# A change to a kernel

A Trainium2 kernel in Tile. Each change is traced through the code before it is run; then its result is given, and at the end why.

## The inputs

From the reference program:

~~~python
D_MODEL = 1024
BATCH = 1
SEQ = 256
DEPTH = 2
HEAD_DIM = 64
CONV_CH = 256
CONV_K = 31
SC_CH = 256
SC_K = 3
SWA_Q_HEADS = 4
SWA_KV_HEADS = 2
WINDOW = 128
BLOCK = 128
FOX_HEADS = 4
N_BUCKETS = 32
MAX_DISTANCE = 128
D_FF = 2816
N_BRANCH = 4
EPS = 1e-6
NEG_INF = -1e30
SWA_COLS = (SWA_Q_HEADS + 2 * SWA_KV_HEADS) * HEAD_DIM
FOX_COLS = 3 * FOX_HEADS * HEAD_DIM + FOX_HEADS
_SIZES = (CONV_CH, CONV_CH,
          SC_CH, SC_CH, SC_CH,
          SWA_Q_HEADS * HEAD_DIM, SWA_KV_HEADS * HEAD_DIM, SWA_KV_HEADS * HEAD_DIM,
          FOX_HEADS * HEAD_DIM, FOX_HEADS * HEAD_DIM, FOX_HEADS * HEAD_DIM, FOX_HEADS,
          N_BRANCH * D_MODEL)
SPLITS = tuple(int(s) for s in np.cumsum(_SIZES)[:-1])
IN_COLS = int(sum(_SIZES))
DEPTH_2 = 4
N_MIXERS = 3
MEM_LEN = 256
DA_HEADS = 8
DA_QK_DIM = 64
DA_V_DIM = 2 * DA_QK_DIM
Q_BLOCK = 128
REL_BUCKETS = 32
REL_MAX_DIST = 128
HG_EXPAND = 128
HG_HEADS = D_MODEL // HG_EXPAND
HG_V_DIM = D_MODEL // HG_HEADS
def setup_inputs(seed=0):
    out = dict(first_inputs(seed))
    for name, value in second_inputs(seed + 1).items():
        if name != "x":
            out[name + "_2"] = value
    return out
def setup_inputs(seed=0):
    import zlib
    import numpy as np
    out = dict(_drawn_inputs(seed))
    spreads = {}
    factors = {'conf_ln_b': 3.394,
     'swa_q_norm': 5.982,
     'swa_k_norm': 6.171,
     'swa_sink': 3.17,
     'fox_q_norm': 4.54,
     'fox_k_norm': 4.076,
     'norm_cross_2': 8.0,
     'norm_ffn_2': 3.164,
     'norm_mem_2': 8.0,
     'norm_final_2': 2.804,
     'da_lk1_2': 4.837,
     'da_lk2_2': 8.0,
     'da_subln_2': 4.53,
     'hg_lower_bounds_2': 6.729,
     'hg_onorm_2': 7.809,
     'sg_vnorm_2': 8.0}
    for name, (base, spread) in spreads.items():
        noise = np.random.default_rng([zlib.crc32(name.encode()), seed]).standard_normal(out[name].shape)
        drawn = base * np.exp(spread * noise) if base else spread * noise
        out[name] = __import__('jax').numpy.asarray(drawn.astype(out[name].dtype))
    for name, factor in factors.items():
        out[name] = (out[name] * factor).astype(out[name].dtype)
    return out
~~~

## The kernel

This version passes the check below. Parts that the changes do not touch are left out, as marked.

~~~python
from contextlib import ExitStack
import concourse.bass as bass
import concourse.tile as tile
from concourse import mybir
from concourse._compat import with_exitstack
F32 = mybir.dt.float32
F32R = mybir.dt.float32r
U32 = mybir.dt.uint32
AF = mybir.ActivationFunctionType
ALU = mybir.AluOpType
AX = mybir.AxisListType
PSUM = bass.MemoryType.PSUM
P = 128
T = 256
D = 1024
NT = 2
# ... lines 17 to 27 left out
for _name, _w in (
    [(f"g_{n}", KT) for n in
     ("ffn1_0", "mix_0", "ffn2_0", "ffn1_1", "mix_1", "ffn2_1",
# ... lines 31 to 36 left out
    + [("hglb", 32), ("honorm", 1), ("sgb", 8)]
# ... lines 38 to 41 left out
BUFS = {"raw": 3, "wh": 5, "wl": 5, "x": 1, "xh": 2, "xl": 2, "oh": 4, "ol": 4, "b4": 14,
        "w2": 6, "ev": 2, "w1": 6, "sm": 24, "ut": 1, "r": 8}
class Norm:
# ... lines 45 to 49 left out
    def prep(self, tok):
        net = self.net
        self.xT[tok] = net.split_T(net.x[tok], None, "acc")
        self.r[tok] = net.rms(net.x[tok])
class Net:
    def __init__(self, ctx, tc, a):
# ... lines 56 to 59 left out
        self.pool = ctx.enter_context(tc.tile_pool(name="sb", bufs=1))
        self.cpool = ctx.enter_context(tc.tile_pool(name="cst", bufs=1))
        self.psum = ctx.enter_context(tc.tile_pool(name="ps", bufs=1, space=PSUM))
# ... lines 63 to 65 left out
    def defer(self, f, passes=1):
        self.later.append([passes, f])
# ... lines 68 to 70 left out
        for e in self.later:
            e[0] -= 1
        for e in due:
            e[1]()
    def flush(self):
        while self.later:
            self.tick()
    def t(self, tag, shape, dt=F32):
        self.n += 1
        return self.pool.tile(list(shape), dt, tag=tag, name=f"{tag}_{self.n}", bufs=BUFS[tag])
    def ps(self, tag):
        self.n += 1
        return self.psum.tile([P, 512], F32, tag=tag, name=f"{tag}_{self.n}",
                              bufs={"lin": 2, "acc": 4, "tr": 1, "at": 1}[tag])
    def c(self, name, shape, dt=F32):
        return self.cpool.tile(list(shape), dt, tag=name, name=name)
    def sm(self, name):
        o, w = _SM[name]
# ... lines 89 to 98 stand in the diff
        self.ones = cst[:, 256:384]
        self.mask_c = cst[:, 384:640]
        self.wf = [self.c(f"wf{l}", [P, KT * 4]) for l in range(L1)]
        for l in range(L1):
            nc.scalar.dma_start(out=self.wf[l], in_=a["w_f"][l])
        self.cm = self.c("cm", [P, 16])
        nc.gpsimd.memset(self.cm, -0.5)
    def rsq(self, ss, n, count):
        nc = self.nc
        m = self.t("sm", [P, n])
        nc.vector.tensor_scalar(out=m, in0=ss, scalar1=1.0 / count, scalar2=EPS, op0=ALU.mult, op1=ALU.add)
        r = self.t("sm", [P, n])
        nc.gpsimd.tensor_tensor(out=r, in0=m, in1=self.cm[:, :n], op=ALU.pow)
        return r
    def rms(self, src):
        nc = self.nc
        junk = self.t("b4", [P, D])
        ss = self.t("sm", [P, 1])
        nc.scalar.activation(out=junk, in_=src, func=AF.Square, accum_out=ss)
        m = self.t("sm", [P, 1])
        nc.vector.tensor_scalar(out=m, in0=ss, scalar1=1.0 / D, scalar2=EPS, op0=ALU.mult, op1=ALU.add)
        r = self.t("r", [P, 1])
        nc.gpsimd.tensor_tensor(out=r, in0=m, in1=self.cm[:, :1], op=ALU.pow)
        return r
    def head_rsq(self, src, nh, dh):
        nc = self.nc
        sq = self.t("w2", [P, nh, dh])
# ... lines 126 to 129 left out
    def tr(self, out, in_):
        self.nc.tensor.transpose(out, in_, self.ident)
    def hl(self, hi, lo, src, scale=None):
        nc = self.nc
        if scale is None:
            nc.scalar.copy(out=hi, in_=src)
            nc.vector.tensor_sub(out=lo, in0=src, in1=hi.bitcast(F32))
        else:
            nc.scalar.activation(out=hi, in_=src, func=AF.Copy if isinstance(scale, float) else AF.Identity,
                                 scale=scale)
            nc.vector.scalar_tensor_tensor(out=lo, in0=src, scalar=scale, in1=hi.bitcast(F32),
                                           op0=ALU.mult, op1=ALU.subtract)
    def split_T(self, src, gain, tag="tr"):
        hi = self.t("xh", [P, KT, P], F32R)
        lo = self.t("xl", [P, KT, P], F32R)
        for half in range(2):
            ps = self.ps(tag)
            for q in range(4):
                k = half * 4 + q
                self.tr(ps[:, q * P : (q + 1) * P], src[:, k * P : (k + 1) * P])
            s = ps.rearrange("p (q t) -> p q t", q=4)
            self.hl(hi[:, half * 4 : half * 4 + 4, :], lo[:, half * 4 : half * 4 + 4, :], s, gain)
        return hi, lo
    def unit(self, src, gain=None):
        nc = self.nc
        raw = self.t("raw", [P, 2048])
        nc.sync.dma_start(out=raw, in_=src)
        out = []
        for h in range(2):
# ... lines 159 to 167 left out
            out.append((hi, lo))
# ... lines 169 to 177 left out
    def lin(self, src, units, evac, extra=None):
        gain = src.gain
        w = [h for j, u in enumerate(units) for h in self.unit(u, None if gain is None else gain[:, 4 * j : 4 * j + 4])]
        for tok in range(NT):
            ps = self.ps("lin")
# ... lines 183 to 198 left out
    def wide(self, lhs, units, acc, tok, first, last, kks=(0, 1)):
# ... lines 200 to 204 left out
    def resid(self, acc, tok, scale):
        nc = self.nc
        for h in range(2):
            xs = self.x[tok][:, h * 512 : (h + 1) * 512]
            nc.vector.scalar_tensor_tensor(out=xs, in0=acc[tok][h], scalar=scale, in1=xs,
                                           op0=ALU.mult, op1=ALU.add)
    def proj(self, lhs, units, nxt, scale=1.0):
        n = units.shape[0]
        acc = [[self.ps("acc") for _ in range(2)] for _ in range(NT)]
        for u in range(n):
            w = self.unit(units[u])
            for tok in range(NT):
                self.wide(lambda kk, tk: lhs(2 * u + kk, tk), w, acc, tok, u == 0, u == n - 1)
                if u == n - 1:
                    self.resid(acc, tok, scale)
                    if nxt is not None:
                        nxt.prep(tok)
    def evac_T(self, ps, out, scale=None, gains=None):
        nc = self.nc
        sb = self.t("ev", [P, 512])
        if scale is None:
            nc.scalar.copy(out=sb, in_=ps)
        else:
            nc.scalar.activation(out=sb, in_=ps, func=AF.Identity, scale=scale)
        def rest():
            pt = self.ps("tr")
            for q in range(4):
                self.tr(pt[:, q * P : (q + 1) * P], sb[:, q * P : (q + 1) * P])
            nc.vector.tensor_copy(out=out, in_=pt.rearrange("p (q t) -> p q t", q=4))
        self.defer(rest)
    def ffn(self, norm, nxt, gu, dn, scale):
# ... lines 236 to 239 left out
        for tok in range(NT):
# ... lines 241 to 244 left out
        def down(c, hT, tok, w, kks=(0, 1)):
# ... lines 246 to 250 left out
        def turn(c, h):
            pt = self.ps("tr")
            for ft in range(2):
                for tok in range(NT):
                    o = (ft * 2 + tok) * P
                    self.tr(pt[:, o : o + P], h[tok][:, ft * P : (ft + 1) * P])
            hi = self.t("oh", [P, 512], F32R)
            lo = self.t("ol", [P, 512], F32R)
            self.hl(hi, lo, pt)
            return c, (hi, lo)
        for c in range(NCH + 1):
            h = [None] * NT
            if c < NCH:
                def evac(tok, ps):
                    s = self.t("w1", [P, 256])
                    nc.scalar.activation(out=s, in_=ps[:, :256], func=AF.Tanh, scale=rh[tok])
# ... lines 267 to 273 left out
            if pend is not None:
# ... lines 275 to 278 left out
                if pc == NCH - 1:
                    for tok in range(NT):
                        down(pc, hT, tok, w)
                        self.resid(acc, tok, scale)
                        if nxt is not None:
                            nxt.prep(tok)
                elif pc == NCH - 2:
                    down(pc, hT, 0, w)
                    down(pc, hT, 1, w, (0,))
                    pend = turn(c, h)
                    down(pc, hT, 1, w, (1,))
                else:
                    down(pc, hT, 0, w)
                    down(pc, hT, 1, w)
                    pend = turn(c, h)
            else:
                pend = turn(c, h)
    def tables(self):
        nc, a = self.nc, self.a
        oh = self.t("b4", [NB, SKEW])
# ... lines 299 to 301 left out
        ps = self.ps("tr")
        nc.tensor.matmul(out=ps[:12, :SKEW], lhsT=rel, rhs=oh, start=True, stop=True)
        row = self.t("b4", [12, SKEW])
# ... lines 305 to 307 left out
        nc.gpsimd.dma_start(out=self.skew, in_=row[:, None, :].broadcast_to((12, P, SKEW)))
    def bias_tile(self, h0):
        nc = self.nc
        b = self.t("b4", [P, 4, 256])
# ... lines 312 to 316 left out
    def mix(self, norm, nxt, l):
# ... lines 318 to 321 left out
        for tok in range(NT):
# ... lines 323 to 327 left out
        def pair():
            return self.t("oh", [P, 2, T], F32R), self.t("ol", [P, 2, T], F32R)
        PAD = 30
        uT = self.t("ut", [P, 2, PAD + T])
        nc.gpsimd.memset(uT[:, :, 0:PAD], 0.0)
        ups = self.ps("at")
        def ev_conv(tok, ps):
            th = self.t("w1", [P, 256])
            nc.scalar.activation(out=th, in_=ps[:, 256:512], func=AF.Tanh, scale=rh[tok])
            ca = self.t("w1", [P, 256])
            nc.scalar.activation(out=ca, in_=ps[:, 0:256], func=AF.Identity, scale=rh[tok])
            u = self.t("w1", [P, 256])
            nc.vector.scalar_tensor_tensor(out=u, in0=th, scalar=1.0, in1=ca, op0=ALU.add, op1=ALU.mult)
            def rest():
                for ct in range(2):
                    self.tr(ups[:, ct * T + tok * P : ct * T + tok * P + P], u[:, ct * P : (ct + 1) * P])
                if tok == NT - 1:
                    nc.scalar.copy(out=uT[:, :, PAD:], in_=ups.rearrange("p (c t) -> p c t", c=2))
# ... lines 346 to 352 stand in the diff
                    s = dw[:, ct * 31 + k : ct * 31 + k + 1]
                    if k == 0:
                        nc.vector.tensor_scalar(out=cacc[:, ct, :], in0=uT[:, ct, 0:T], scalar1=s,
                                                scalar2=dwb[:, ct : ct + 1], op0=ALU.mult, op1=ALU.add)
                    else:
                        nc.vector.scalar_tensor_tensor(out=cacc[:, ct, :], in0=uT[:, ct, k : k + T], scalar=s,
                                                       in1=cacc[:, ct, :], op0=ALU.mult, op1=ALU.add)
                    yield
        tap = taps()
        def conv_steps(n):
            for _ in range(n):
                if next(tap, 0) == 0:
                    return
        qkT = self.t("b4", [P, 4, T])
        def heads_T(ps, tok, nq, nh, gq, gk, out):
            w = nh * 64
            g8 = self.t("sm", [P, 1])
            nc.vector.tensor_scalar(out=g8, in0=gq, scalar1=0.125, scalar2=None, op0=ALU.mult)
            z = self.t("w2", [P, w])
            nc.scalar.activation(out=z, in_=ps[:, :w], func=AF.Identity, scale=r[tok])
            rs = self.head_rsq(z, nh, 64)
            def rest():
                zn = self.t("w2", [P, nh, 64])
                nc.vector.tensor_mul(out=zn, in0=z.rearrange("p (h d) -> p h d", h=nh),
                                     in1=rs[:, :, None].broadcast_to((P, nh, 64)))
                pt = self.ps("tr")
                n = w // P
                zf = zn.rearrange("p h d -> p (h d)")
                for q in range(n):
                    self.tr(pt[:, q * P : (q + 1) * P], zf[:, q * P : (q + 1) * P])
                p3 = pt.rearrange("p (q t) -> p q t", q=4)
                m = nq // P
                sl = slice(tok * P, (tok + 1) * P)
                nc.scalar.activation(out=out[:, 0:m, sl], in_=p3[:, 0:m, :], func=AF.Identity, scale=g8)
                nc.scalar.activation(out=out[:, m:n, sl], in_=p3[:, m:n, :], func=AF.Identity, scale=gk)
            self.defer(rest)
        def ev_fqk(tok, ps):
# ... lines 390 to 397 stand in the diff
        nc.vector.tensor_mul(out=wf.rearrange("p (k h) -> p k h", k=KT), in0=wf.rearrange("p (k h) -> p k h", k=KT),
                             in1=norm.gain[:, :, None].broadcast_to((P, KT, 4)))
        wf2 = self.t("sm", [P, KT, 2, 4], F32R)
        wf3 = wf.rearrange("p (k h) -> p k h", k=KT)
        self.hl(wf2[:, :, 0, :], wf2[:, :, 1, :], wf3)
        fps = self.ps("at")
        def forget(tok, k, x, start, stop):
            self.mm(fps[:, tok * 8 : tok * 8 + 8], x, wf2[:, k, :, :].rearrange("p e h -> p (e h)"), start, stop)
        self.lin(norm, [win[4], win[5]], ev_fv, forget)
        conv_steps(10)
        z = self.t("sm", [P, 2, 4])
        for tok in range(NT):
            nc.vector.scalar_tensor_tensor(out=z[:, tok, :], in0=fps[:, tok * 8 : tok * 8 + 4], scalar=r[tok],
                                           in1=self.sm(f"bf_{l}"), op0=ALU.mult, op1=ALU.add)
            nc.vector.scalar_tensor_tensor(out=z[:, tok, :], in0=fps[:, tok * 8 + 4 : tok * 8 + 8], scalar=r[tok],
                                           in1=z[:, tok, :], op0=ALU.mult, op1=ALU.add)
        mn = self.t("sm", [P, 2, 4])
        nc.vector.tensor_scalar(out=mn, in0=z, scalar1=0.0, scalar2=None, op0=ALU.min)
# ... lines 416 to 425 left out
        cps = self.ps("tr")
# ... lines 427 to 431 left out
        kps = self.ps("tr")
# ... lines 433 to 438 left out
        nck1 = self.t("b4", [P, 4, T])
# ... lines 440 to 443 left out
        sps = self.ps("at")
        def ev_sc(tok, ps):
            sx = self.t("w1", [P, 256])
            nc.scalar.activation(out=sx, in_=ps[:, 256:512], func=AF.Identity, scale=r[tok])
# ... lines 448 to 450 left out
            def rest():
                for ct in range(2):
                    self.tr(sps[:, ct * T + tok * P : ct * T + tok * P + P], m[:, ct * P : (ct + 1) * P])
                if tok == NT - 1:
                    nc.scalar.copy(out=sT[:, :, 2:], in_=sps.rearrange("p (c t) -> p c t", c=2))
                    self.defer(short)
            self.defer(rest)
        scw = self.sm(f"sc_{l}")
        def short():
            sacc = self.t("w2", [P, 2, T])
            bps = self.ps("tr")
            for ct in range(2):
                for k in range(3):
                    s = scw[:, ct * 3 + k : ct * 3 + k + 1]
                    if k == 0:
                        nc.vector.tensor_scalar(out=sacc[:, ct, :], in0=sT[:, ct, 0:T], scalar1=s, scalar2=None,
                                                op0=ALU.mult)
                    else:
                        nc.vector.scalar_tensor_tensor(out=sacc[:, ct, :], in0=sT[:, ct, k : k + T], scalar=s,
                                                       in1=sacc[:, ct, :], op0=ALU.mult, op1=ALU.add)
                for tok in range(NT):
                    self.tr(bps[:, ct * T + tok * P : ct * T + tok * P + P], sbp[:, tok, ct * P : (ct + 1) * P])
            nc.vector.tensor_mul(out=sacc, in0=sacc, in1=bps.rearrange("p (c t) -> p c t", c=2))
            lhs["sc"] = pair()
            self.hl(lhs["sc"][0], lhs["sc"][1], sacc)
        self.lin(norm, [win[6], win[7]], ev_sc)
        conv_steps(10)
        aT = self.t("b4", [P, 3, T])
        av = self.t("w1", [P, 2, P])
        def ev_a(tok, ps):
            heads_T(ps, tok, 256, 6, self.sm(f"swq_{l}"), self.sm(f"swk_{l}"), aT)
# ... lines 482 to 488 stand in the diff
        sink = self.sm(f"sink_{l}")
        opair = {}
        def softmax_T(s, negm, n, sinks=None):
            w = (n + 1) * P
            su = self.t("sm", [P, 2])
            p = self.t("w2", [P, 2, T])
            for e in range(2):
                nc.scalar.activation(out=p[:, e, :w], in_=s[:, e, :w], func=AF.Exp, bias=negm[:, e : e + 1],
                                     accum_out=su[:, e : e + 1])
            if sinks is not None:
                d = self.t("sm", [P, 2])
                nc.vector.tensor_add(out=d, in0=sinks, in1=negm)
                ed = self.t("sm", [P, 2])
                nc.scalar.activation(out=ed, in_=d, func=AF.Exp)
                s2 = self.t("sm", [P, 2])
                nc.vector.tensor_add(out=s2, in0=su, in1=ed)
                su = s2
            ri = self.t("sm", [P, 2])
# ... lines 507 to 510 left out
            pt = self.ps("at")
            for e in range(2):
                for kb in range(n + 1):
                    o = (e * (n + 1) + kb) * P
                    self.tr(pt[:, o : o + P], p[:, e, kb * P : (kb + 1) * P])
            ptb = self.t("w2", [P, 2, n + 1, P])
            nc.scalar.copy(out=ptb, in_=pt[:, : 2 * w].rearrange("p (e k t) -> p e k t", e=2, k=n + 1))
            return ptb
        def attend(name, j, n, ptb, val):
# ... lines 520 to 522 left out
            o2 = self.ps("at")
# ... lines 524 to 531 left out
        def swa(j, n):
            w = (n + 1) * P
            s = self.t("w2", [P, 2, T])
            m = self.t("sm", [P, 2])
            for e in range(2):
# ... lines 537 to 540 left out
                nc.vector.tensor_tensor_reduce(out=s[:, e, :w], in0=ps[:, :w], in1=bias[:, h, T - w : T],
                                               scale=1.0, scalar=sink[:, 2 * j + e : 2 * j + e + 1],
                                               op0=ALU.add, op1=ALU.max, accum_out=m[:, e : e + 1])
            negm = self.t("sm", [P, 2])
            nc.vector.tensor_scalar(out=negm, in0=m, scalar1=-1.0, scalar2=None, op0=ALU.mult)
            ptb = softmax_T(s, negm, n, sink[:, 2 * j : 2 * j + 2])
            attend("swa", j, n, ptb, lambda kb, e: av[:, kb, e * 64 : e * 64 + 64])
        def fox(j, n):
            w = (n + 1) * P
            s = self.t("w2", [P, 2, T])
            negm = self.t("sm", [P, 2])
            for e in range(2):
                o = e * 64
                h = 2 * j + e
                ps = self.ps("acc")
                self.mm(ps[:, :w], qkT[o : o + 64, j, n * P : (n + 1) * P], qkT[o : o + 64, 2 + j, 0:w],
                        True, True)
                nk = nck0[:, h, :] if n == 0 else nck1[:, h, :]
                nc.vector.scalar_tensor_tensor(out=s[:, e, :w], in0=ps[:, :w], scalar=cq[:, n, h : h + 1],
                                               in1=nk, op0=ALU.add, op1=ALU.add)
# ... lines 561 to 570 stand in the diff
            for tok in range(NT):
                acc = [None, None]
                acc[tok] = [self.ps("acc"), self.ps("acc")]
                self.wide(lambda kk, tk: (hi[:, kk, tk * P : (tk + 1) * P], lo[:, kk, tk * P : (tk + 1) * P]),
                          w, acc, tok, True, True)
                for h in range(2):
                    sl = slice(h * 512, (h + 1) * 512)
                    dst = merged[tok][:, sl] if b == 0 else self.t("w2", [P, 512])
                    nc.vector.scalar_tensor_tensor(out=dst, in0=th[tok][:, sl], scalar=1.0, in1=acc[tok][h],
# ... lines 580 to 585 stand in the diff
                i = 2 * b + half
                for job in jobs[:2]:
                    job()
                jobs = jobs[2:]
                def ev_g(tok, ps):
                    nc.scalar.activation(out=th[tok][:, half * 512 : (half + 1) * 512], in_=ps, func=AF.Tanh,
                                         scale=rh[tok])
                self.lin(norm, [win[10 + 2 * i], win[11 + 2 * i]], ev_g)
                conv_steps(8)
            if b == 2:
# ... lines 596 to 602 stand in the diff
        gh = self.t("sm", [P, 2])
        nc.vector.tensor_scalar(out=gh, in0=self.sm(f"lng_{l}"), scalar1=0.5, scalar2=None, op0=ALU.mult)
        bh = self.t("sm", [P, 2])
        nc.vector.tensor_scalar(out=bh, in0=self.sm(f"lnb_{l}"), scalar1=0.5, scalar2=None, op0=ALU.mult)
        pt = self.ps("tr")
        for tok in range(NT):
            for ct in range(2):
                self.tr(pt[:, tok * T + ct * P : tok * T + ct * P + P], cacc[:, ct, tok * P : (tok + 1) * P])
        st = self.t("sm", [P, 2, 6])
        mv = self.t("sm", [P, 2, 2])
        for tok in range(NT):
            nc.vector.bn_stats(out=st[:, tok, :], in_=pt[:, tok * T : (tok + 1) * T])
            nc.vector.bn_aggr(out=mv[:, tok, :], in_=st[:, tok, :])
        rs = self.rsq(mv[:, :, 1], 2, 1)
        p2 = self.ps("at")
        for tok in range(NT):
            y = self.t("w1", [P, T])
            nc.vector.tensor_scalar(out=y, in0=pt[:, tok * T : (tok + 1) * T], scalar1=mv[:, tok, 0:1],
                                    scalar2=rs[:, tok : tok + 1], op0=ALU.subtract, op1=ALU.mult)
            for ct in range(2):
                self.tr(p2[:, ct * T + tok * P : ct * T + tok * P + P], y[:, ct * P : (ct + 1) * P])
        lhs["conf"] = pair()
        hi, lo = lhs["conf"]
        v = self.t("w2", [P, 2, T])
        for ct in range(2):
            nc.vector.tensor_scalar(out=v[:, ct, :], in0=p2[:, ct * T : (ct + 1) * T], scalar1=gh[:, ct : ct + 1],
                                    scalar2=bh[:, ct : ct + 1], op0=ALU.mult, op1=ALU.add)
        th = self.t("w2", [P, 2, T])
        nc.scalar.activation(out=th, in_=v, func=AF.Tanh)
        w = self.t("w2", [P, 2, T])
        nc.vector.scalar_tensor_tensor(out=w, in0=th, scalar=1.0, in1=v, op0=ALU.add, op1=ALU.mult)
# ... lines 634 to 656 stand in the diff
        for tok in range(NT):
            hi = self.t("xh", [P, KT, P], F32R)
            lo = self.t("xl", [P, KT, P], F32R)
            self.hl(hi, lo, self.memT[tok])
            mT.xT[tok] = (hi, lo)
        u = a["ca_kv"][i]
        self.kT = [self.t("b4", [P, 4, T]) for _ in range(2)]
        self.v = [self.t("b4", [P, D]) for _ in range(NT)]
        for c in range(2):
            def ev(tok, ps):
                self.evac_T(ps, self.kT[c][:, :, tok * P : (tok + 1) * P])
            self.lin(mT, [u[2 * c], u[2 * c + 1]], ev)
        for c in range(2):
            def ev(tok, ps):
                nc.scalar.copy(out=self.v[tok][:, c * 512 : (c + 1) * 512], in_=ps)
            self.lin(mT, [u[4 + 2 * c], u[5 + 2 * c]], ev)
        self.flush()
    def cross(self, norm, nxt, i):
# ... lines 675 to 677 left out
        for tok in range(NT):
            sc[tok] = self.t("r", [P, 1])
            nc.vector.tensor_scalar(out=sc[tok], in0=norm.r[tok], scalar1=0.0625, scalar2=None, op0=ALU.mult)
        oT = [None] * 4
        u = a["ca_q"][i]
        for c in range(2):
            qT = self.t("b4", [P, 4, T])
# ... lines 685 to 687 left out
            self.flush()
            pT = self.t("b4", [P, 4, T])
            for tok in range(NT):
# ... lines 691 to 701 left out
                p = self.t("w2", [P, 2, T])
                for e in range(2):
                    nc.scalar.activation(out=p[:, e, :], in_=s3[:, e, :], func=AF.Exp, scale=sc[tok],
# ... lines 705 to 710 left out
                pt = self.ps("at")
                for e in range(2):
                    for mt in range(2):
                        o = (2 * e + mt) * P
                        self.tr(pt[:, o : o + P], p[:, e, mt * P : (mt + 1) * P])
                nc.vector.tensor_copy(out=pT[:, :, tok * P : (tok + 1) * P],
                                      in_=pt.rearrange("p (q t) -> p q t", q=4))
            for e in range(2):
                h = 2 * c + e
                o2 = self.ps("at")
# ... lines 721 to 728 left out
                oT[h] = (hi, lo)
        self.proj(lambda k, tok: tuple(z[:, k % 2, tok * P : (tok + 1) * P] for z in oT[k // 2]), a["ca_o"][i], nxt)
    def head_proj(self, oT, units, nxt):
        self.proj(lambda k, tok: tuple(z[:, k % 4, :] for z in oT[k // 4][tok]), units, nxt)
    def diff(self, norm, nxt, i, j):
# ... lines 734 to 738 left out
        for e in range(2):
            jk = self.t("w1", [P, 64])
            nc.vector.tensor_tensor_reduce(out=jk, in0=lv[:, e * P : e * P + 64], in1=lv[:, e * P + 64 : e * P + P],
                                           scale=1.0, scalar=0.0, op0=ALU.mult, op1=ALU.add,
# ... lines 743 to 748 left out
        gs = self.t("r", [P, 1])
        nc.vector.tensor_scalar(out=gs, in0=self.sm(f"subln_{j}"), scalar1=1.0 - lam_init, scalar2=None, op0=ALU.mult)
        r8 = [None] * NT
        for tok in range(NT):
# ... lines 753 to 755 left out
        oT = [[None] * NT for _ in range(2)]
        for g in range(2):
            bias = self.bias_tile(4 + 4 * g)
            qT = self.t("b4", [P, 4, T])
            kT = self.t("b4", [P, 4, T])
            v = self.t("b4", [P, 2, 512])
# ... lines 762 to 765 left out
            def ev_v(tok, ps):
                nc.scalar.activation(out=v[:, tok, :], in_=ps, func=AF.Identity, scale=norm.r[tok])
# ... lines 768 to 770 left out
            self.flush()
            ob = self.t("b4", [P, 2, 512])
            for h in range(4):
                pt = self.ps("at")
                for n in range(NT):
                    w = (n + 1) * P
                    s = self.t("w2", [P, 2, T])
# ... lines 778 to 792 left out
                    nc.vector.tensor_mul(out=rl, in0=ri[:, 1:2], in1=nlam)
                    a1 = self.t("w1", [P, T])
                    nc.vector.tensor_scalar(out=a1[:, :w], in0=s[:, 1, :w], scalar1=rl, scalar2=None, op0=ALU.mult)
                    at = self.t("w1", [P, T])
                    nc.vector.scalar_tensor_tensor(out=at[:, :w], in0=s[:, 0, :w], scalar=ri[:, 0:1],
                                                   in1=a1[:, :w], op0=ALU.mult, op1=ALU.add)
                    for kb in range(n + 1):
                        self.tr(pt[:, (n + kb) * P : (n + kb + 1) * P], at[:, kb * P : (kb + 1) * P])
                pb = self.t("w2", [P, 384])
                nc.scalar.copy(out=pb, in_=pt[:, 0:384])
                hs = slice(h * P, (h + 1) * P)
                po = self.ps("at")
                self.mm(po[:, 0:P], pb[:, 0:P], v[:, 0, hs], True, True)
                self.mm(po[:, P:T], pb[:, P : 2 * P], v[:, 0, hs], True, False)
                self.mm(po[:, P:T], pb[:, 2 * P : 3 * P], v[:, 1, hs], False, True)
                nc.scalar.copy(out=ob[:, :, hs], in_=po[:, 0:T].rearrange("p (n d) -> p n d", n=2))
            for tok in range(NT):
                o = ob[:, tok, :]
                rs = self.head_rsq(o, 4, P)
# ... lines 812 to 818 stand in the diff
        pt = self.ps("at")
        for h in range(4):
            self.tr(pt[:, h * P : (h + 1) * P], on[:, h, :])
        hi = self.t("oh", [P, 4, P], F32R)
        lo = self.t("ol", [P, 4, P], F32R)
        f = "p h t -> p (h t)"
        self.hl(hi.rearrange(f), lo.rearrange(f), pt, gain)
        return hi, lo
    def hgrn(self, norm, nxt, i):
        nc, a = self.nc, self.a
        r = norm.r
        rh = [None] * NT
        for tok in range(NT):
            rh[tok] = self.t("r", [P, 1])
            nc.vector.tensor_scalar(out=rh[tok], in0=r[tok], scalar1=0.5, scalar2=None, op0=ALU.mult)
        hm = self.t("b4", [P, 6, P])
        nc.scalar.dma_start(out=hm, in_=a["hmask"])
        lr = self.sm("hglb").rearrange("p (l h) -> p l h", l=L2)
        mx = self.t("sm", [P, 8])
# ... lines 838 to 841 left out
        nc.vector.tensor_sub(out=le, in0=lr, in1=mx[:, None, :].broadcast_to((P, L2, 8)))
# ... lines 843 to 860 left out
        oT = [[None] * NT for _ in range(2)]
        gl, key, q, v, sg = ([None] * 2 for _ in range(5))
        f = "p h t -> p (h t)"
        def to_T(ps, scale, then):
            sb = self.t("ev", [P, 512])
            nc.scalar.activation(out=sb, in_=ps, func=AF.Identity, scale=scale)
            def rest():
                pt = self.ps("tr")
                for h in range(4):
                    self.tr(pt[:, h * P : (h + 1) * P], sb[:, h * P : (h + 1) * P])
                then(pt)
            self.defer(rest)
# ... lines 873 to 875 left out
        def forget(g):
            gl[g] = self.t("b4", [P, 4, T])
            key[g] = self.t("b4", [P, 4, T])
            def ev(tok, ps):
                sl = slice(tok * P, (tok + 1) * P)
                def then(pt):
                    e = self.t("w2", [P, 4, P])
# ... lines 883 to 892 left out
        def query(g):
            q[g] = self.t("b4", [P, 4, T])
            def ev(tok, ps):
                def then(pt):
                    e = self.t("w2", [P, 4, P])
# ... lines 898 to 903 left out
        def value(g):
            v[g] = self.t("b4", [P, 2, 512])
            def ev(tok, ps):
                nc.scalar.activation(out=v[g][:, tok, :], in_=ps, func=AF.Identity, scale=r[tok])
            chunk(2, g, ev)
        def gate(g):
            sg[g] = self.t("b4", [P, 2, 512])
            def ev(tok, ps):
                e = self.t("ev", [P, 512])
                nc.scalar.activation(out=e, in_=ps, func=AF.Tanh, scale=rh[tok])
# ... lines 914 to 918 left out
        def levels(g):
            A = [self.t("w2", [P, 4, P]) for _ in range(NT)]
            A01 = self.t("w2", [P, 4, P])
            fg, qp, kp = gl[g], self.t("b4", [P, 4, T]), key[g]
            tot = self.t("b4", [P, 4, T])
# ... lines 924 to 928 left out
            def take(ps, tok, lev):
                nc.vector.copy_predicated(out=A[tok], mask=hm.bitcast(U32)[:, lev, None, :].broadcast_to((P, 4, P)),
                                          data=ps.rearrange("p (h t) -> p h t", h=4))
            def scores(qq, lev):
                out = []
                for tok in range(NT):
# ... lines 935 to 939 left out
                    out.append(ps)
# ... lines 941 to 947 left out
            while m < 128:
# ... lines 949 to 963 left out
                def half(z, e):
                    return z.rearrange("p h (b e m) -> p (h b) e m", e=2, m=m)[:, :, e, :]
                c2 = cur.rearrange("p (b e) -> p b e", e=2)
                nc.vector.tensor_mul(out=half(kp, 0), in0=half(kp, 0), in1=c2[:, :, 1:2].broadcast_to((P, nb, m)))
                nc.vector.tensor_mul(out=half(qp, 1), in0=half(qp, 1), in1=c2[:, :, 0:1].broadcast_to((P, nb, m)))
# ... lines 969 to 975 left out
                yield
            ps = self.ps("acc")
            for h in range(4):
                self.mm(ps[:, h * P : (h + 1) * P], kp[:, h, 0:P], qp[:, h, P:T], True, True)
            nc.scalar.copy(out=A01, in_=ps.rearrange("p (h t) -> p h t", h=4))
            yield
            for tok in range(NT):
                ob = self.ps("acc")
                for h in range(4):
                    hs = slice(h * P, (h + 1) * P)
                    self.mm(ob[:, hs], A[tok][:, h, :], v[g][:, tok, hs], True, tok == 0)
                    if tok:
                        self.mm(ob[:, hs], A01[:, h, :], v[g][:, 0, hs], False, True)
                o = self.t("w2", [P, 512])
                nc.scalar.copy(out=o, in_=ob)
                rs = self.head_rsq(o, 4, P)
                on = self.t("w2", [P, 4, P])
                for h in range(4):
# ... lines 994 to 1000 stand in the diff
        lv = levels(0)
        next(lv)
        query(1)
        next(lv)
        next(lv)
        value(0)
        next(lv)
        next(lv)
        gate(0)
        for _ in lv:
            pass
        lv = levels(1)
        for _ in range(3):
            next(lv)
        value(1)
        for _ in range(3):
            next(lv)
        gate(1)
        self.flush()
# ... lines 1020 to 1022 left out
        self.head_proj(oT, a["hg_out"], nxt)
    def sgu(self, norm, nxt, i):
        nc, a = self.nc, self.a
        r = norm.r
        gbc = self.t("b4", [P, D])
        nc.gpsimd.dma_start(out=gbc, in_=a["sg_vnorm"].broadcast_to((P, D)))
        wT = self.t("b4", [P, 8, P])
        nc.gpsimd.dma_start(out=wT, in_=a["sg_ws"])
        nc.vector.tensor_mul(out=wT, in0=wT, in1=self.triu[:, None, :].broadcast_to((P, 8, P)))
        v = [self.t("b4", [P, D]) for _ in range(NT)]
        uu = [self.t("b4", [P, D]) for _ in range(NT)]
        un = a["sg_in"]
        for dst, c0 in ((v, 2), (uu, 0)):
            for c in range(2):
                def ev(tok, ps):
                    nc.scalar.activation(out=dst[tok][:, c * 512 : (c + 1) * 512], in_=ps, func=AF.Gelu,
                                         scale=r[tok])
                    if dst is v and c == 1:
                        rv = self.rms(v[tok])
                        nc.vector.scalar_tensor_tensor(out=v[tok], in0=v[tok], scalar=rv, in1=gbc,
                                                       op0=ALU.mult, op1=ALU.mult)
                n = (c0 + c) * 2
                self.lin(norm, [un[n], un[n + 1]], ev)
        bs = self.sm("sgb")
        oT = [[None] * NT for _ in range(2)]
        for g in range(2):
            for tok in range(NT):
                ps = self.ps("acc")
                y = self.t("w2", [P, 4, P])
                for h in range(4):
                    gg = 4 * g + h
                    cs = slice(gg * P, (gg + 1) * P)
                    self.mm(ps[:, h * P : (h + 1) * P], wT[:, gg, :], v[tok][:, cs], True, True)
# ... lines 1056 to 1062 stand in the diff
        a = self.a
        steps = []
        for l in range(L1):
            steps.append((f"ffn1_{l}", lambda n, x, l=l: self.ffn(n, x, a["ffn1_gu"][l], a["ffn1_dn"][l], 0.5)))
            steps.append((f"mix_{l}", lambda n, x, l=l: self.mix(n, x, l)))
            steps.append((f"ffn2_{l}", lambda n, x, l=l: self.ffn(n, x, a["ffn2_gu"][l], a["ffn2_dn"][l], 0.5)))
        for i in range(L2):
            if i % 3 == 0:
                steps.append((f"nmix_{i}", lambda n, x, i=i: self.diff(n, x, i, i // 3)))
            elif i % 3 == 1:
                steps.append((f"nmix_{i}", lambda n, x, i=i: self.hgrn(n, x, i)))
            else:
                steps.append((f"nmix_{i}", lambda n, x, i=i: self.sgu(n, x, i)))
            steps.append((f"ncross_{i}", lambda n, x, i=i: self.cross(n, x, i)))
            steps.append((f"nffn_{i}", lambda n, x, i=i: self.ffn(n, x, a["ffn_gu"][i], a["ffn_dn"][i], 1.0)))
# ... lines 1078 to 1098 stand in the diff
                nc.sync.dma_start(out=out[tok * P : (tok + 1) * P, :], in_=self.x[tok])
            return
        gf = self.t("b4", [P, D])
        nc.gpsimd.dma_start(out=gf, in_=a["norm_final"].broadcast_to((P, D)))
        for tok in range(NT):
            r = self.rms(self.x[tok])
            y = self.t("b4", [P, D])
            for h in range(2):
                sl = slice(h * 512, (h + 1) * 512)
                nc.vector.scalar_tensor_tensor(out=y[:, sl], in0=self.x[tok][:, sl], scalar=r, in1=gf[:, sl],
                                               op0=ALU.mult, op1=ALU.mult)
                nc.sync.dma_start(out=out[tok * P : (tok + 1) * P, sl], in_=y[:, sl])
BUFS["ut2"] = 1
@with_exitstack
def kernel_body(ctx: ExitStack, tc: tile.TileContext, a, out, first=0, last=None):
    Net(ctx, tc, a).run(out, first, last)
def _bucket(np, dist):
    f = np.float32
# ... lines 1117 to 1119 left out
def _layout(inputs):
# ... lines 1121 to 1141 left out
    a["x"] = i["x"].reshape(T, D)
    a["mem"] = i["mem_2"].reshape(T, D)
# ... lines 1144 to 1148 left out
    ca, cb, sb, sc, sx, aq, ak, av, fq, fk, fv, ff, zg = (
        np.arange(cols[n], cols[n + 1]) for n in range(13))
    hp = np.concatenate([np.arange(64) + 64 * h for h in (0, 2, 1, 3)])
    gates = np.concatenate([zg[b * D : (b + 1) * D] for b in (1, 3, 2, 0)])
    order = np.concatenate([ca, cb, fq, fk, fv, sb, sc, sx, aq[hp], ak, av, gates])
# ... lines 1154 to 1166 left out
    a["norm_final"] = i["norm_final_2"].reshape(1, D)
# ... lines 1168 to 1173 left out
    sm = np.zeros((P, NSM), f32)
# ... lines 1175 to 1196 left out
    put("g_mem", chan(i["norm_mem_2"]))
# ... lines 1198 to 1201 left out
    put("honorm", i["hg_onorm_2"][0][:, None])
# ... lines 1203 to 1210 left out
    a["cst"] = np.concatenate([ident, triu, ones, 0 * ones, cur], axis=1)
# ... lines 1212 to 1217 left out
    for e in range(7):
        m = 1 << e
        lev.append((s // (2 * m) == t // (2 * m)) & (s % (2 * m) < m) & (t % (2 * m) >= m))
    a["hmask"] = np.stack(lev[:5] + [lev[5] | lev[6] | lev[7]], axis=1).astype(f32)
    return {k: np.ascontiguousarray(v) for k, v in a.items()}
def kernel(**inputs):
# ... lines 1224 to 1231 left out
    out = nc.dram_tensor("out_0_dram", (T, D), F32, kind="ExternalOutput").ap()
# ... lines 1233 to 1235 left out
    return r.results[0]["out_0_dram"].reshape(1, T, D)
~~~

## The check

Each version is built for the chip and then run in the instruction-level simulator with its race detector on. The run must end, and the outputs must be finite and agree with the reference within bounds. A version can fail by a data race, a semaphore race, a deadlock, NaN or inf, wrong values, a read of memory that it has not written, or a refusal by the build. The simulator fills memory that was never written with NaN and refuses most reads of bytes that still belong to an earlier tile. Tile gives a tile its slot at its first write; tiles of one tag take their slots in the order in which the code first writes them, while other ready work may be reordered; a deadlock over slots is found when the kernel is built.

## Change 1, to the kernel above

~~~diff
--- before.py
+++ after.py
@@ -89,10 +89,14 @@
         return self.small[:, o : o + w]
     def consts(self):
         nc, a = self.nc, self.a
+        cst = self.c("cst", [P, 640])
+        nc.scalar.dma_start(out=cst[:, 0:P], in_=a["cst"][:, 0:P])
+        self.x = [self.c(f"x{tok}", [P, D]) for tok in range(NT)]
+        for tok in range(NT):
+            nc.sync.dma_start(out=self.x[tok], in_=a["x"][tok * P : (tok + 1) * P, :])
         self.small = self.c("small", [P, NSM])
         nc.scalar.dma_start(out=self.small, in_=a["small"])
-        cst = self.c("cst", [P, 640])
-        nc.scalar.dma_start(out=cst, in_=a["cst"])
+        nc.scalar.dma_start(out=cst[:, P:640], in_=a["cst"][:, P:640])
         self.ident = cst[:, 0:128]
         self.tri_ones = cst[:, 128:384]
         self.triu = cst[:, 128:256]
@@ -346,7 +350,9 @@
             self.defer(rest)
         self.lin(norm, [win[0], win[1]], ev_conv)
         dw, dwb = self.sm(f"dw_{l}"), self.sm(f"dwb_{l}")
-        cacc = self.t("w2", [P, 2, T])
+        m1 = self.t("b4", [P, 2, 512])
+        cacc = m1[:, 0, :].rearrange("p (c t) -> p c t", c=2)
+        nck0 = m1[:, 1, :].rearrange("p (h t) -> p h t", h=4)
         def taps():
             for k in range(31):
                 for ct in range(2):
@@ -390,8 +396,8 @@
             heads_T(ps, tok, 256, 8, self.sm(f"fxq_{l}"), self.sm(f"fxk_{l}"), qkT)
         self.lin(norm, [win[2], win[3]], ev_fqk)
         conv_steps(10)
-        fv = self.t("w2", [P, 2, 256])
-        sbp = self.t("w2", [P, 2, 256])
+        m2 = self.t("b4", [P, 2, 2, 256])
+        fv, sbp = m2[:, 0, :, :], m2[:, 1, :, :]
         def ev_fv(tok, ps):
             nc.scalar.activation(out=fv[:, tok, :], in_=ps[:, 0:256], func=AF.Identity, scale=r[tok])
             nc.scalar.activation(out=sbp[:, tok, :], in_=ps[:, 256:512], func=AF.Identity, scale=r[tok])
@@ -482,7 +488,6 @@
             nc.scalar.activation(out=av[:, tok, :], in_=ps[:, 384:512], func=AF.Identity, scale=r[tok])
         self.lin(norm, [win[8], win[9]], ev_a)
         conv_steps(10)
-        nck0 = self.t("w2", [P, 4, P])
         nc.vector.tensor_sub(out=nck0, in0=self.mask_c[:, None, P:T].broadcast_to((P, 4, P)),
                              in1=nck1[:, :, 0:P])
         nc.vector.tensor_sub(out=nck1, in0=self.mask_c[:, None, :].broadcast_to((P, 4, T)), in1=nck1)
@@ -561,10 +566,10 @@
             nc.vector.tensor_reduce(out=negm, in_=s[:, :, :w], axis=AX.X, op=ALU.max, negate=True)
             ptb = softmax_T(s, negm, n)
             attend("fox", j, n, ptb, lambda kb, e: fv[:, kb, (2 * j + e) * 64 : (2 * j + e) * 64 + 64])
-        self.flush()
         jobs = [lambda: fox(0, 0), lambda: fox(0, 1), lambda: fox(1, 0), lambda: fox(1, 1),
                 lambda: swa(0, 0), lambda: swa(0, 1), lambda: swa(1, 0), lambda: swa(1, 1)]
         merged = [self.t("b4", [P, D]) for _ in range(NT)]
+        mT = [None] * NT
         def branch(b, name, th):
             w = self.unit(a["w_br"][l, b])
             hi, lo = lhs[name]
@@ -580,6 +585,8 @@
                                                    op0=ALU.add, op1=ALU.mult)
                     if b:
                         nc.vector.tensor_add(out=merged[tok][:, sl], in0=merged[tok][:, sl], in1=dst)
+                if b == 3:
+                    mT[tok] = self.split_T(merged[tok], 0.5)
         for b, name in enumerate(("sc", "fox", "swa", "conf")):
             th = [self.t("b4", [P, D]) for _ in range(NT)]
             for half in range(2):
@@ -596,7 +603,6 @@
                 conv_steps(99)
                 self.conv_norm(cacc, l, lhs, pair)
             branch(b, name, th)
-        mT = [self.split_T(merged[tok], 0.5) for tok in range(NT)]
         self.proj(lambda k, tok: (mT[tok][0][:, k, :], mT[tok][1][:, k, :]), a["w_out"][l], nxt)
     def conv_norm(self, cacc, l, lhs, pair):
         nc = self.nc
@@ -634,23 +640,27 @@
         self.hl(hi, lo, w)
     def mem_prep(self):
         nc, a = self.nc, self.a
-        self.memT = []
+        self.memT = [None] * NT
+        g = self.sm("g_mem")
         for tok in range(NT):
             m = self.t("b4", [P, D])
             nc.scalar.dma_start(out=m, in_=a["mem"][tok * P : (tok + 1) * P, :])
-            rr = self.rms(m)
-            nc.vector.tensor_scalar(out=m, in0=m, scalar1=rr, scalar2=None, op0=ALU.mult)
             out = self.c(f"memT{tok}", [P, KT, P])
-            g = self.sm("g_mem")
-            for half in range(2):
-                ps = self.ps("tr")
-                for q in range(4):
-                    k = half * 4 + q
-                    self.tr(ps[:, q * P : (q + 1) * P], m[:, k * P : (k + 1) * P])
-                nc.vector.tensor_mul(out=out[:, half * 4 : half * 4 + 4, :],
-                                     in0=ps.rearrange("p (q t) -> p q t", q=4),
-                                     in1=g[:, half * 4 : half * 4 + 4, None].broadcast_to((P, 4, P)))
-            self.memT.append(out)
+            self.memT[tok] = out
+            def scale(m=m, out=out):
+                rr = self.rms(m)
+                nc.vector.tensor_scalar(out=m, in0=m, scalar1=rr, scalar2=None, op0=ALU.mult)
+                self.defer(lambda: turn(m, out), 2)
+            def turn(m, out):
+                for half in range(2):
+                    ps = self.ps("at")
+                    for q in range(4):
+                        k = half * 4 + q
+                        self.tr(ps[:, q * P : (q + 1) * P], m[:, k * P : (k + 1) * P])
+                    nc.vector.tensor_mul(out=out[:, half * 4 : half * 4 + 4, :],
+                                         in0=ps.rearrange("p (q t) -> p q t", q=4),
+                                         in1=g[:, half * 4 : half * 4 + 4, None].broadcast_to((P, 4, P)))
+            self.defer(scale, 4 + 2 * tok)
     def mem_kv(self, i):
         nc, a = self.nc, self.a
         mT = Norm(self, None)
@@ -812,7 +822,7 @@
                 on = self.t("w2", [P, 4, P])
                 nc.vector.tensor_mul(out=on, in0=o.rearrange("p (h d) -> p h d", h=4),
                                      in1=rs[:, :, None].broadcast_to((P, 4, P)))
-                oT[g][tok] = self.heads_hl(on, gs)
+                self.defer(lambda on=on, g=g, tok=tok: oT[g].__setitem__(tok, self.heads_hl(on, gs)))
         self.mem_kv(i)
         self.head_proj(oT, a["da_out"][j], nxt)
     def heads_hl(self, on, gain):
@@ -994,7 +1004,7 @@
                     hs = slice(h * P, (h + 1) * P)
                     nc.vector.scalar_tensor_tensor(out=on[:, h, :], in0=o[:, hs], scalar=rs[:, h : h + 1],
                                                    in1=sg[g][:, tok, hs], op0=ALU.mult, op1=ALU.mult)
-                oT[g][tok] = self.heads_hl(on, self.sm("honorm"))
+                self.defer(lambda on=on, tok=tok: oT[g].__setitem__(tok, self.heads_hl(on, self.sm("honorm"))))
         forget(0)
         query(0)
         forget(1)
@@ -1056,7 +1066,7 @@
                     nc.vector.scalar_tensor_tensor(out=y[:, h, :], in0=ps[:, h * P : (h + 1) * P],
                                                    scalar=bs[:, gg : gg + 1], in1=uu[tok][:, cs],
                                                    op0=ALU.add, op1=ALU.mult)
-                oT[g][tok] = self.heads_hl(y, None)
+                self.defer(lambda y=y, g=g, tok=tok: oT[g].__setitem__(tok, self.heads_hl(y, None)))
         self.mem_kv(i)
         self.head_proj(oT, a["sg_out"], nxt)
     def plan(self):
@@ -1078,21 +1088,16 @@
         return steps
     def run(self, out, first=0, last=None):
         nc, a = self.nc, self.a
-        self.x = []
-        for tok in range(NT):
-            xt = self.c(f"x{tok}", [P, D])
-            nc.scalar.dma_start(out=xt, in_=a["x"][tok * P : (tok + 1) * P, :])
-            self.x.append(xt)
         steps = self.plan()[first:last]
         norms = [Norm(self, self.sm("g_" + s[0])) for s in steps]
         for tok in range(NT):
             norms[0].prep(tok)
         self.tables()
-        done_mem = False
         for k, (name, f) in enumerate(steps):
-            if name.startswith("n") and not done_mem:
+            if name == "ffn2_1" or (k == 0 and name.startswith("n")):
                 self.mem_prep()
-                done_mem = True
+                if k == 0:
+                    self.flush()
             f(norms[k], norms[k + 1] if k + 1 < len(steps) else None)
         if last is not None:
             for tok in range(NT):
~~~

### Trace

1. Hunks in order.
 - `consts`: `cst` [P,640] is loaded by two scalar-queue DMAs (columns 0:128 and 128:640); `x0`, `x1` are loaded from `nc.sync`, now before `small`.
 - `mix`: `cacc` and `nck0` become halves of `m1`, and `fv`, `sbp` halves of `m2`. Both are tag `b4`, 4 KiB per partition; the tag `w2` loses four tiles.
 - The later `nck0` allocation is removed.
 - `self.flush()` before `jobs` is removed; `mT = [None] * NT` is added.
 - `branch`: at `b == 3` each tok calls `split_T` (tags `xh`, `xl`, `tr`); the list after the loop is removed.
 - `mem_prep`: scale and transposes are deferred by 4 or 6 passes, plus 2; PSUM tag `tr` becomes `at`.
 - `diff`, `hgrn`, `sgu`: `heads_hl` (tags `at`, `oh`, `ol`) is deferred.
 - `run`: x loading is gone; `mem_prep` is called before `ffn2_1`.

2. `consts`. The two writes cover columns 0..127 and 128..639, 640 in all, matching `concatenate([ident, triu, ones, 0 * ones, cur])` at 5 x 128. `self.ident` reads only the first part, `mask_c` 384:640 only the second. Each reader depends on the DMA that wrote its columns, so queue order is not needed. `self.x` is read first by `norms[0].prep`, in `run`. The call to `consts` is in unprinted lines of `__init__`, but `self.sm` needs `self.small` from it before `prep`, so `self.x` exists too.

3. Shapes of `m1`, `m2`. `m1[:, 0, :]` is [P,512], viewed as (2,256) for `cacc`; `m1[:, 1, :]` as (4,128) for `nck0`, the shape it had. `m2[:, 0]` is [P,2,256]. All are fp32 SBUF with partition in dim 0, so the engine operands stay legal. 2*512*4 = 4096 bytes equals the [P,D] tiles of `b4`, so no slot grows. `cacc` taps k=0, 1, 30 write bytes 0..2047; `nck0` writes 2048..4095. The regions are disjoint and every byte read is written: `cacc` by tap 0 per `ct`, `nck0` by the `tensor_sub` before any `fox` job.

4. Is `b4` (14) enough in `mix`? Printed tiles live at the peak: the bias tile, `m1`, `qkT`, `m2`, `nck1`, `aT`, two `merged`, two `th`: 10. The next branch's `th` brings 12 while the old pair drains. Unprinted lines may add temporaries; two slots are spare on the printed count. First-write order: `qkT` is written in the deferred `rest` of the fqk lin, `m1` at the following `conv_steps(10)` or later; neither waits on a later tile.

5. Removed flush: what was pending? After `self.lin(norm, [win[8], win[9]], ev_a)` the tok 1 `rest` of `heads_T` for `aT` can be queued, perhaps `short` too. `tick` sits in unprinted lines of `lin`. The passing code bounds it: `ups` must be finished by its tok 1 `rest` in the fqk lin, before the taps of `conv_steps(10)` read `uT`. By the same rhythm the `sps` `rest` for tok 1 runs in the `ev_a` lin, before `fox` first writes its own `at` tile. `fox(0,0)`, `fox(0,1)` read `qkT` (three lins earlier) and `fv` (direct evacuation). `aT` is first read by `swa` at b=1, after two gate lins; `lhs["sc"]` is read by `branch(0, ...)`, also after two. Both writers have run.

6. Does the pending `z` (`w2`) block `fox`? Its reader comes after `fox(0,0)` and `fox(0,1)` in code order. Live: `z`, then `s`, `p`, `ptb`: 4 of 6, thanks to four departed residents. `sm` pins `rs` and `g8` and each fox takes a few of 24. `oh`/`ol`: sc, fox, swa, conf are four pairs for four slots, whichever of sc and fox comes first.

7. `branch` at b=3. The `if` sits after `for h`, inside `for tok`, so both 512-column halves of `merged[tok]` are added before the transposes. `xh` has 2 slots, held by `norm.xT`; its last readers are the b=3 gate lins, issued before this branch. So tok 0 and tok 1 get slots. `acc` uses two tiles per tok out of four; `tr` has no other open holder. `mT` is read only in `proj`, afterwards.

8. `mem_prep`. `scale` binds `m`, `out` as defaults and passes them to `turn`, so the late-bound name `turn` is harmless: it takes both as arguments. `e[1]()` passes none, which fits. With D_FF 2816 there are 11 chunks, so passes 4..8 plausibly end inside `ffn2_1`; if not, `diff`'s printed `self.flush()` inside `for g` runs them before `mem_kv` reads `memT`. `ffn` prints no use of `at`, and each half's `at` tile is read by its `tensor_mul` before the next is written. `r` has 8: `rh` 2, `r2` 2, `rr` 2, `nxt.r` 2, with `norm.r` and `rr` released early. `m` holds two `b4` slots through an `ffn` that prints no `b4` tile but the `junk` of `rms`.

9. `diff`. g=0: `on` for tok 0 and 1 stay in `w2` until ticks of g=1's lins, or its `flush`. `at` is closed there, since every `po` has been copied to `ob`. g=1: the queue drains in `mem_kv`, whose last line is `self.flush()`, before `head_proj` indexes `oT`. Defaults bind `on`, `g`, `tok`; `gs` is one tile. Four `oh`/`ol` pairs fit four slots.

10. `sgu`. No lin separates g=0 from g=1, so four `y` tiles wait: 4 of 6 `w2` slots and no other `w2` tile is printed in that loop. `mem_kv` drains them through one `at` slot in turn; each PSUM tile is read by its own `hl` before the next transposes.

11. `hgrn`. Is `w2` short? At tok 0's end `A[1]`, `A01`, `o`, `sq`, `on` are live, 5, as `A[0]` has been read by the matmul that `o` depends on. At tok 1 `o` is copied after the last reads of `A[1]` and `A01`, so `on0`, `o`, `sq`, `on1` fit. Then `levels(1)` runs three `next(lv)` with `on0`, `on1` still queued, until `value(1)` ticks. `A[0]`, `A[1]` bring 4; `A01` has no write until the end. Two slots remain for temporaries in unprinted lines 941-963; the printed loop writes `kp`, `qp`, of `b4` size, and reads `cur`. `g` is the generator's own argument, so `oT[g]` is right. The final drain needs `mem_kv` in unprinted lines 1020-1022; the printed call to `head_proj` follows them, and `mem_kv`'s flush would empty the queue. Nothing printed contradicts it.

12. PSUM safety. The moved transposes use `at` (in `mem_prep` instead of `tr`) or, in `split_T`, still `tr`, and run later or earlier than before; both are one-bank tiles and Tile orders same-bank access of two engines. The transposes write PSUM tiles of their own, so no open matmul group is disturbed. VectorE reads one PSUM input in `tensor_mul` of `turn`, which the Trainium skill allows (at most one tensor input from PSUM).

13. Weighing. No printed line yields a fault. The riskiest change is deferring `heads_hl` in `hgrn`, which pins two `w2` tiles across the start of `levels(1)`; `value(1)`'s ticks release them, with two slots spare meanwhile. Next is the removed flush, closed by the gate lins before `branch(0, ...)` and `swa`. A slot deadlock would be the likeliest failure if hidden temporaries exceed the spare slots. The forecast is a pass.

Verdict before the run: it passes the check (chance of passing: 83 in 100).

### Result

The version passed the check.

## Why change 1 passed

A near version deadlocked:

~~~text
DeadlockException: Deadlock detected!
Tile ut2_1413_7084 (needed by I-7085, InstMemset from kernel.py::447) is waiting for a slot of tag 'ut2' of pool 'sb' (bufs=1); all of that tag's slots are held by ut2_390_2043.
Tile w2_455_2310 (needed by I-2311, InstActivation from kernel.py::500) is waiting for a slot of tag 'w2' of pool 'sb' (bufs=6); all of that tag's slots are held by w2_332_1745, w2_360_1871, w2_429_2242, w2_436_2271, w2_449_2298, w2_450_2300.
Tile lin_600_2889 (needed by I-2890, InstMatmult from kernel.py::175) is waiting for a slot of tag 'lin' of pool 'ps' (bufs=2); all of that tag's slots are held by lin_561_2734, lin_562_2760.
[cut]
~~~

From that version to this one:

~~~diff
--- before.py
+++ after.py
@@ -351,5 +351,7 @@
         self.lin(norm, [win[0], win[1]], ev_conv)
         dw, dwb = self.sm(f"dw_{l}"), self.sm(f"dwb_{l}")
-        cacc = self.t("w2", [P, 2, T])
+        m1 = self.t("b4", [P, 2, 512])
+        cacc = m1[:, 0, :].rearrange("p (c t) -> p c t", c=2)
+        nck0 = m1[:, 1, :].rearrange("p (h t) -> p h t", h=4)
         def taps():
             for k in range(31):
@@ -395,6 +397,6 @@
         self.lin(norm, [win[2], win[3]], ev_fqk)
         conv_steps(10)
-        fv = self.t("w2", [P, 2, 256])
-        sbp = self.t("w2", [P, 2, 256])
+        m2 = self.t("b4", [P, 2, 2, 256])
+        fv, sbp = m2[:, 0, :, :], m2[:, 1, :, :]
         def ev_fv(tok, ps):
             nc.scalar.activation(out=fv[:, tok, :], in_=ps[:, 0:256], func=AF.Identity, scale=r[tok])
@@ -487,5 +489,4 @@
         self.lin(norm, [win[8], win[9]], ev_a)
         conv_steps(10)
-        nck0 = self.t("w2", [P, 4, P])
         nc.vector.tensor_sub(out=nck0, in0=self.mask_c[:, None, P:T].broadcast_to((P, 4, P)),
                              in1=nck1[:, :, 0:P])
@@ -1096,4 +1097,6 @@
             if name == "ffn2_1" or (k == 0 and name.startswith("n")):
                 self.mem_prep()
+                if k == 0:
+                    self.flush()
             f(norms[k], norms[k + 1] if k + 1 < len(steps) else None)
         if last is not None:
~~~

The change could most easily have broken at `w2` (6 slots) once `self.flush()` before `jobs` was gone. A queued `heads_T` closure keeps its `z` in `w2` until its `rest` reads it, and that `rest` can now come after `fox(0, 0)` and `fox(0, 1)` in code order.

In the near version `cacc`, `fv`, `sbp` and `nck0` were also `w2` tiles. Its message shows all six slots held and `w2_455_2310` waiting, needed by an `InstActivation` at kernel.py:500. Counted from the diff's line numbers, that is the `Exp` that first writes `p` in `softmax_T`. The first number of each id counts the calls of `t` and `ps`. `w2_450` stands five before the waiting tile, as `s` does before `p` in `fox`; `w2_449` and, 13 before it, `w2_436` fit `ptb` of `fox(0, 0)` and `nck0`, so the waiting `p` is most likely that of `fox(0, 1)`. The other three are then likely `cacc`, `fv` and one pending `z`. `sbp` is allocated directly after `fv`, and no neighbour of `w2_360` is listed, so it seems to have left already. The `lin` and `ut2` waiters look like followers.

The deciding rule is stated with the check: a tag's tiles are first written in code order. A `zn` coded after `p` therefore cannot go ahead of it to free `z`, while `fv` and `nck0` are still needed by `fox`.

Here `m1 = self.t("b4", [P, 2, 512])` and `m2 = self.t("b4", [P, 2, 2, 256])` move the four residents to `b4`, which has 14 slots. `fox` is left with `w2` for its temporaries and any pending `z`.

On a chip. No chip run of this version is shown, and a pass in the simulator leaves that open.

The trace in hindsight. Step 6 decided it: it asks whether the pending `z` blocks `fox` and answers with the four residents that left `w2`. Step 4 supplies the other half; its 10 printed `b4` tiles, 12 with the next `th`, recount correctly against 14. Step 13 ranks the `hgrn` deferral first, while the near version broke in `mix`. Steps 4, 5, 8 and 11 lean on left-out lines (extra temporaries, where `tick` runs, `levels`, the final drain in `hgrn`). The pass settles those doubts about slots for the build. Step 6 counts one `z`, and the ids fit one. They also suggest that `ptb` of `fox(0, 0)` stays until `fox(0, 1)`: `z`, that `ptb`, `s` and `p` still make 4 of 6, while `cacc`, `fv` and `nck0` beside them would make 7. So three of the four departed residents, without `sbp`, were likely the ones in the way.

To carry over. When a flush before a slot-hungry section is removed, count for each tag the long-lived tiles, the tiles held by queued closures and the section's own temporaries, in code order of first writes.
